# A change to a kernel

A Trainium2 kernel in raw Bass. Each change is traced through the code before it is run; then its result is given, and at the end why.

## The inputs

From the reference program:

~~~python
D_MODEL = 1024
BATCH = 1
SEQ = 128
DEPTH = 2
DEC_BATCH = 1
DEC_SEQ = 512
PAST_LEN = 128
GRID_W = 64
N_MIXERS = 2
N_MLA_LAYERS = (DEPTH + 1) // 2
N_NAT_LAYERS = DEPTH // 2
MLA_HEADS = 16
MLA_NOPE_DIM = 64
MLA_ROPE_DIM = 32
MLA_V_DIM = 64
MLA_Q_LORA = 384
MLA_KV_LORA = 256
MLA_IN_DIM = MLA_Q_LORA + MLA_KV_LORA + MLA_ROPE_DIM
MLA_SCALE = (MLA_NOPE_DIM + MLA_ROPE_DIM) ** -0.5
ROPE_THETA = 10000.0
NAT_HEADS = 16
NAT_HEAD_DIM = D_MODEL // NAT_HEADS
NAT_SCALE = NAT_HEAD_DIM ** -0.5
WIN_H = 8
WIN_W = 16
Q_COLS = WIN_W
K_COLS = 2 * WIN_W
N_COL_BLOCKS = GRID_W // Q_COLS
N_EXPERTS = 16
N_GROUPS = 4
EXPERTS_PER_GROUP = N_EXPERTS // N_GROUPS
TOPK_GROUPS = 1
TOP_K = 2
D_EXPERT = 256
Q_BLOCK = 128
NORM_EPS = 1e-6
NEG_INF = -1e30
kernel_name = 'hybrid_mla_natten_grouped_moe_diffusion_step'
~~~

The reference program's inputs, by name, type and shape:

~~~text
x_prompt: float32 [1, 128, 1024]
x_sample: float32 [1, 512, 1024]
cache_mla_ckv: float32 [1, 1, 128, 256]
cache_mla_krope: float32 [1, 1, 128, 32]
cache_nat_k: float32 [1, 1, 128, 16, 64]
cache_nat_v: float32 [1, 1, 128, 16, 64]
c: float32 [1, 1024]
c_ctx: float32 [1024]
w_ada: float32 [2, 1024, 6144]
b_ada: float32 [2, 6144]
norm_mix: float32 [2, 1024]
norm_ffn: float32 [2, 1024]
norm_final: float32 [1024]
mla_w_in: float32 [1, 1024, 672]
mla_q_norm: float32 [1, 384]
mla_w_uq: float32 [1, 384, 1536]
mla_kv_norm: float32 [1, 256]
mla_w_ukv: float32 [1, 256, 2048]
mla_w_o: float32 [1, 1024, 1024]
nat_w_qkv: float32 [1, 1024, 3072]
nat_rpb: float32 [1, 16, 15, 31]
nat_w_o: float32 [1, 1024, 1024]
w_router: float32 [1024, 16]
router_bias: float32 [16]
moe_w_gate: float32 [2, 16, 1024, 256]
moe_w_up: float32 [2, 16, 1024, 256]
moe_w_down: float32 [2, 16, 256, 1024]
~~~

## The kernel

This version passes the check below. Parts that the changes do not touch are left out, as marked.

~~~python
from contextlib import ExitStack
import numpy as np
import concourse.bass as bass
from concourse import mybir
F32 = mybir.dt.float32
I32 = mybir.dt.int32
U32 = mybir.dt.uint32
ALU = mybir.AluOpType
ACT = mybir.ActivationFunctionType
AXX = mybir.AxisListType.X
P = 128
D = 1024
KD = D // P
NT = 5
CTX = 4
TOK = NT * P
DEPTH = 2
# ... lines 18 to 23 left out
MLA_SCALE = float(QD) ** -0.5
# ... lines 25 to 35 left out
MAXT = E + XTILES
TILES = MAXT + 2
STAT = E - 1
# ... lines 39 to 53 left out
K_IOTA, K_LT, K_STEP, K_BASE, K_FIRST = 0, 128, 384, 388, 404
NK = 420
def constants():
# ... lines 57 to 83 left out
    k[:, K_IOTA:K_IOTA + P] = np.arange(1, P + 1)
# ... lines 85 to 89 left out
def build(nc, a, o):
    with ExitStack() as ctx:
        def sem(name):
            return ctx.enter_context(nc.semaphore(name))
# ... lines 94 to 99 left out
        R = sb("rows", 6 * D)
        BIG = sb("big", 20480)
# ... lines 102 to 109 left out
        rti = sb("slot_of", 6 * NT, P, U32)
# ... lines 111 to 118 left out
        def x_(t):
            return X[:, t * D:(t + 1) * D]
# ... lines 121 to 126 left out
        def big(off, n, k=None):
            assert off + n <= 20480
            v = BIG[:, off:off + n]
            return v if k is None else v.rearrange("p (k n) -> p k n", k=k)
        def bank(b, n=512, at=0):
            return PS[:, b * 512 + at:b * 512 + at + n]
# ... lines 133 to 165 left out
        yb = [big(13568 + i * D, D) for i in range(2)]
        grow = big(512, D)
        last_tok = big(1536, 15)
        moved_tok = big(1552, 13)
        last = big(1568, 26).rearrange("p (x n) -> p x n", x=2)
        moved = big(1600, 22).rearrange("p (x n) -> p x n", x=2)
        first_tok = big(1632, 1)
        tok_at, gate_at = info[:, 0:STAT], info[:, STAT:2 * STAT]
        place = big(9344, 2 * NT * P).rearrange("p (q n) -> p q n", n=P)
        in_tile = big(10624, 2 * NT * TILES).rearrange("p (q n) -> p q n", n=TILES)
        paid = big(10896, 4 * NT * TILES).rearrange("p (q x n) -> p q x n", x=2, n=TILES)
        vecs = big(7000, P)
        vecb = big(7128, P)
        lgT = [big(7040 + i * P, P) for i in range(2)]
        toep = BIG[0:H, 12416:12416 + 2 * ROWS * TOEP * ROWS].rearrange("h (v r d a) -> h v r d a", v=2, r=ROWS, a=ROWS)
# ... lines 181 to 186 stand in the diff
        pay2 = big(1920, NT)
        upto_M = [rt[:, MZ:MZ + E]] + [big(6400 + t * E, E) for t in range(NT - 1)]
        GU = [big(2304, 4096), big(15616, 4096), W[:, 0:4096], W[:, 4096:8192], HT[:, 0:4096]]
        DN = [W[:, 8192:10240], W[:, 10240:12288], R[:, 0:2048], R[:, 2048:4096]]
        gfin = HT[:, 4096:4096 + D]
        modD = nc.dram_tensor("modrows", [DEPTH, 2, 6 * D], F32).ap()
        toepD = nc.dram_tensor("toeplitz", [H, 2 * ROWS, TLEN], F32).ap()
        hD, xD = ([nc.dram_tensor(f"{n}rows{l}", [TOK + P, D], F32).ap() for l in range(DEPTH)] for n in "hx")
        s_const, s_x, s_vec, s_par, s_ck = (sem(n) for n in ("const_in", "x_in", "vec_in", "gains_and_router_in", "mlacache_in"))
        s_yz, s_toep, s_toepd, s_rows = (sem(n) for n in (
            "scratch_zeroed", "toep_built", "toep_stored", "bias_rows_and_rpb_in"))
        s_vt, s_vc, s_cond, s_sg = (sem(n) for n in ("vec_transposed", "vec_copied", "cond_ready", "cond_sigmoid"))
        s_dve, s_pool, s_act = sem("dve_chain"), sem("pool_chain"), sem("act_chain")
        NORMS = ("m0", "f0", "m1", "f1", "fin")
        n_sd, n_rs, n_ha, n_hd, n_tr, n_ta, n_td = (sem(f"norm_{n}") for n in (
            "sqrt", "rstd", "scaled", "h_dve", "transposed", "hT_act", "hT_dve"))
        n_st = sem("norm_stored")
# ... lines 204 to 214 left out
        x_rdy = sem("x_ready")
        r_ab = sem("rows_in")
        r_g = sem("gates_in")
        m_mm, m_b, m_cp, m_st, m_tr, m_md = (sem(f"ada_{n}") for n in ("products", "bias_in", "rows", "stored", "transposed", "columns"))
        w_in = [sem(f"w_in{i}") for i in range(5)]
        w_half = sem("w_in3_second_half")
        w_used = [sem(f"w_used{i}") for i in range(3)] + [None] * 2
        g_mm, g_ea, g_ed = (sem(f"products_{x}") for x in ("done", "taken_act", "taken_dve"))
# ... lines 223 to 225 left out
        l_sd, l_rs, l_n, l_tr, l_ta, l_td, l_rope, l_qr, k_rc = (sem(n) for n in (
            "lat_sqrt", "lat_rstd", "lat_normed", "lat_transposed", "lat_T_act", "lat_T_dve",
            "k_rope_ready", "q_rope_ready", "krope_copied"))
        a_s, a_mx, a_ex, a_ri, a_pt, a_pa, a_pd, a_pv, a_oc, a_o = (sem(f"att_{n}") for n in (
            "scores", "max", "exp", "rinv", "pT", "pT_act", "pT_dve", "pv", "oT_raw", "oT"))
        k_mm, k_ea, k_ed, q_mm, q_ea = (sem(n) for n in ("kT_done", "kT_act", "kT_dve", "qT_done", "qT_act"))
# ... lines 232 to 237 left out
        b_in = [sem(f"bias_in{i}") for i in range(4)]
        b_ok = sem("bias_masked")
        qk_mm, qk_ea, qk_ed = sem("qkT_done"), sem("qkT_act"), sem("qkT_dve")
        kc_in, kc_tr, kc_ta, kc_td = sem("natcache_in"), sem("kc_ko_transposed"), sem("kcT_kout_act"), sem("kcT_kout_dve")
        ko_out = sem("kout_stored")
        vs_in = sem("v_shifted")
        rr_lt, rr_lc, rr_lg, rr_sg, rr_m, rr_cnt, rr_tot, rr_tab, rr_hot, rr_info = (sem(n) for n in (
            "logitsT_parts", "logitsT_copied", "logits", "scores", "choice", "ranks", "choices_summed", "tile_table", "first_slots", "first_info"))
        u_in = [sem(f"expert_gateup_in{i}") for i in range(5)]
        d_in = [sem(f"expert_down_in{i}") for i in range(4)]
        DNS = (4, 4, 3, 3)
        e_gw, e_dw, e_gi, e_ys = ([[sem(f"moe{l}_{n}{i}") for i in range(2)] for l in range(DEPTH)] for n in (
            "gateup_in", "down_in", "rows_in", "y_stored"))
        e_tab, e_next = ([sem(f"moe{l}_{n}") for l in range(DEPTH)] for n in ("tables_ready", "last_tiles_moved"))
        c_in = [sem(f"x_back{t}") for t in range(NT)]
        (e_tr, e_ta, e_td, e_gu, e_sg, e_ga, e_ac, e_at, e_ae, e_dn, e_gr, e_yd) = (
            [sem(f"moe{l}_{n}") for l in range(DEPTH)] for n in (
# ... lines 255 to 260 stand in the diff
                 + [("ada", 0, j) for j in range(4, 12)] + [("wo0", 0, 0), ("wo0", 0, 1)] + [("ada", 1, j) for j in range(4)],
                 [("ada", 1, 4), ("qkv", 0, 4), ("qkv", 0, 5), ("ada", 1, 5), ("ada", 1, 6), ("ada", 1, 7)] + [("qkv", 0, 2), ("qkv", 0, 3)]
                 + [("ada", 1, 8), ("ada", 1, 9), ("qkv", 0, 0), ("ada", 1, 10), ("ada", 1, 11), ("qkv", 0, 1), ("wo1", 0, 0), ("wo1", 0, 1)]]
        SLOTS_ = [[0, 1, 2, 3, 0, 1, 2, 0, 2] + [0, 1] * 4 + [0, 1] + [2] * 4,
                  [4, 1, 2, 0, 0, 0, 1, 2, 0, 0, 1, 0, 0, 2, 0, 2]]
        def in_columns(i):
            return i % 12 < 4
        def col_rank(i):
            return i if i < 4 else i - 8
        def row_rank(i):
            return i - 4 if i < 12 else i - 8
        def ada_bank(i):
# ... lines 273 to 293 left out
        def _(sp):
# ... lines 295 to 324 left out
            for l in range(DEPTH):
# ... lines 326 to 348 left out
                sp.wait_ge(e_gi[l][1], 16)
# ... lines 350 to 353 left out
                sp.wait_ge(e_gi[l][0], 16)
# ... lines 355 to 371 left out
                trips = sp.value_load(rtx[0:1, 31:32], min_val=1, max_val=5)
                with sp.Fori(0, trips) as i:
                    free = sp.value_load(rtx[0:1, bass.ds(i + MAXT, 1)], min_val=11, max_val=21)
                    for j in range(2):
                        dn = sp.value_load(rtx[0:1, bass.ds(i * 2 + (STAT - 1 + j), 1)], min_val=0, max_val=E - 1)
                        gu = sp.value_load(rtx[0:1, bass.ds(i * 2 + (STAT + j), 1)], min_val=0, max_val=E - 1)
                        sp.wait_ge(e_dn[l], free + j)
                        sp.dma_start(DN[2 + j], a["down"][l][bass.ds(dn, 1)]).then_inc(e_dw[l][j], 16)
                        sp.wait_ge(e_gu[l], free + (j + 1))
                        sp.dma_start(GU[j], a["gu"][l][bass.ds(gu, 1)]).then_inc(e_gw[l][j], 16)
                sp.wait_ge(e_dn[l], trips * 2 + (STAT - 2))
                last = sp.value_load(rtx[0:1, bass.ds(trips * 2 + (STAT - 1), 1)], min_val=0, max_val=E - 1)
                sp.dma_start(DN[2], a["down"][l][bass.ds(last, 1)]).then_inc(e_dw[l][0], 16)
                if l == 0:
                    static_load(1, 1)
                    sp.wait_ge(c_in[2], 16)
                    for n in range(2, len(LOADS[1])):
# ... lines 389 to 395 stand in the diff
            sp.wait_ge(ko_out, 16)
        @block.gpsimd
        def _(pool):
            chain = [0]
            def link(ins):
                chain[0] += 1
                ins.then_inc(s_pool, 1)
                pool.wait_ge(s_pool, chain[0])
            def spread(dst, l, cond, m, sm):
                pool.dma_start(dst, bass.AP(modD.tensor, ((l * 2 + cond) * 48 + m) * P, [[0, P], [1, D]])).then_inc(sm, 16)
            def rows_in(s, l, m):
                for c in range(2):
# ... lines 408 to 431 left out
            for v, (d0, d1) in enumerate(((0, 31), (7, 23))):
                for r in range(ROWS):
                    ins = pool.tensor_scalar(toep[:, v, r, TOEP - 16 - d1:TOEP - 16 - d0, :], rpbr[:, 31 - d1:31 - d0, 7 - r:15 - r], -1.0, None, ALU.mult)
# ... lines 435 to 450 left out
            def rotate(src, dst, t, nh):
# ... lines 452 to 455 left out
                link(pool.tensor_tensor(tm[0], x1, cs, ALU.mult))
                link(pool.tensor_tensor(tm[1], x2, sn, ALU.mult))
                link(pool.tensor_tensor(tm[2], x1, sn, ALU.mult))
                link(pool.tensor_tensor(tm[3], x2, cs, ALU.mult))
                link(pool.tensor_tensor(dst[:, :, :, 0, :], tm[0], tm[1], ALU.subtract))
                return pool.tensor_tensor(dst[:, :, :, 1, :], tm[2], tm[3], ALU.add)
# ... lines 462 to 464 left out
                link(rotate(halves(lat[:, t, QL + KVL:IN_DIM], 1), halves(krw[:, t, :], 1), t, 1))
            pool.tensor_copy(krw[:, 5, :], lat[:, CTX, QL + KVL:IN_DIM]).then_inc(l_rope, 1)
            pool.wait_ge(l_n, 10)
            pool.dma_start(o["ckv"], lat[:, CTX, QL:QL + KVL]).then_inc(s_out, 16)
            pool.wait_ge(s_out, 32)
            pool.nop().then_inc(l_qr, 1)
            pool.wait_ge(g_ea, AT_EA["uq"] + 10)
            pool.wait_ge(g_ed, AT_ED["uq"] + 10)
            for t in range(4):
                v = q[:, t, :].rearrange("p (h n) -> p h n", h=H)[:, :, NOPE:QD].rearrange("p h (x f i) -> p h x f i", x=2, f=2)
                link(rotate(v, v, t, H))
            pool.nop().then_inc(l_qr, 1)
# ... lines 477 to 483 stand in the diff
                    pool.memset(biasb[i][:, :, 0:P], 0.0).then_inc(b_ok, 1)
                def bias_masks(h):
                    pool.wait_ge(b_in[h % 4], 48 * (h // 4 + 1) + 16)
                    for n, v in enumerate((0, 2)):
                        mask = const[:, C_MASK + n * LOCAL:C_MASK + (n + 1) * LOCAL]
                        b = biasb[h % 4][:, v, P:]
                        pool.tensor_tensor(b, b, mask, ALU.add).then_inc(b_ok, 1)
                for i in range(16, 24):
                    mod_rows(i)
                pool.wait_ge(kc_ta, 2)
                pool.wait_ge(kc_td, 2)
# ... lines 495 to 507 left out
            for l in range(DEPTH):
# ... lines 509 to 515 left out
                pool.dma_start(rk, a["const"][:, NCONST:]).then_inc(r_ab, 16)
                pool.wait_ge(x_rdy, hrow(s, NT))
                gates_in(s, l, 40)
                def rows_of(token, par):
                    pool.indirect_dma_start(gat[par], None, hD[l], bass.IndirectOffsetOnAxis(
                        ap=token.bitcast(U32), axis=0)).then_inc(e_gi[l][par], 16)
# ... lines 522 to 527 left out
                def add_rows(token, par):
                    pool.indirect_dma_start(xD[l], bass.IndirectOffsetOnAxis(ap=token.bitcast(U32), axis=0),
                                            yb[par], None, compute_op=ALU.add).then_inc(e_ys[l][par], 16)
                def last_token(n):
                    return last_tok[:, n:n + 1]
                def add_static(n):
                    pool.wait_ge(e_yd[l], n + 1)
                    if n:
                        pool.wait_ge(e_ys[l][(n - 1) % 2], 16 * ((n - 1) // 2 + 1))
                    add_rows(tok_at[:, n:n + 1], n % 2)
                for n in range(3, STAT + 2):
# ... lines 539 to 541 left out
                    rows_of(tok_at[:, n:n + 1] if n < STAT else last_token(n - STAT + 3), n % 2)
# ... lines 543 to 549 left out
                trips = pool.value_load(rtx[0:1, 31:32], min_val=1, max_val=5)
                with pool.Fori(0, trips) as i:
                    for par in range(2):
                        pool.wait_ge(e_gi[l][par], i * 16 + 16 * 8)
                        pool.wait_ge(e_ys[l][par], i * 16 + 16 * 7)
                    pool.nop().then_inc(e_gate, 1)
                    pool.tensor_copy(moved_tok, last_tok[:, 2:15]).then_inc(e_next[l], 1)
                    pool.wait_ge(e_next[l], i * 2 + 1)
                    pool.nop().then_inc(e_gate, 1)
                    pool.tensor_copy(last_tok[:, 0:13], moved_tok).then_inc(e_next[l], 1)
                    pool.wait_ge(e_next[l], i * 2 + 2)
                    pool.nop().then_inc(e_gate, 1)
                    for j in range(2):
                        pool.wait_ge(e_yd[l], i * 2 + (STAT + j))
                        pool.wait_ge(e_ys[l][1 - j], i * 16 + (112, 128)[j])
                        pool.nop().then_inc(e_gate, 1)
                        add_rows(last_token(j), j)
# ... lines 567 to 576 stand in the diff
                if w_used[w_slot(what, l, j)[0]] is not None:
                    pe.nop().then_inc(w_used[w_slot(what, l, j)[0]], 1)
            def transpose(dst, src, n=P):
                return pe.transpose(dst, src, const[0:n, C_ID:C_ID + n])
            def ada(l, j):
                i = l * 12 + (FRONT.index(j) if l * 12 + j < 4 else j)
                if i >= 2:
                    pe.wait_ge(m_cp, i if 4 <= i <= 16 else i - 1)
                if 13 <= i < 16:
                    pe.wait_ge(m_md, col_rank(i))
                slot = w_wait(pe, "ada", l, j)
                w = w_(slot, KD, 512)
# ... lines 589 to 673 left out
            def gemm_unit(name, u, n, ks, lhs, rhs, done=None):
# ... lines 675 to 918 left out
            def moe(l):
                trips = None
                def rows_T(par, gi):
                    pe.wait_ge(e_gi[l][par], gi)
# ... lines 923 to 933 left out
                def acts_T(ready):
                    pe.wait_ge(e_ac[l], ready)
# ... lines 936 to 938 left out
                def down(b, w_in_, w_ready, tiles, free, out=1):
                    pe.wait_ge(w_in_, w_ready)
                    pe.wait_ge(e_ae[l], tiles)
                    if free is not None:
                        pe.wait_ge(e_yd[l], free)
# ... lines 944 to 957 left out
                    acts_T(n + 1)
                pe.wait_ge(rr_tab, l + 1)
                trips = pe.value_load(rtx[0:1, 31:32], min_val=1, max_val=5)
                with pe.Fori(0, trips) as i:
                    rows_T(1, i * 16 + 16 * 8)
                    for j in range(2):
                        gateup(j, e_gw[l][j], i * 16 + 16, i * 2 + (STAT + 1 + j))
                        if j == 0:
                            rows_T(j, i * 16 + 16 * 8)
                        down(2 + j, e_dw[l][j], i * 16 + 16, i * 2 + (STAT + j), i * 2 + (STAT - 1 + j))
                        acts_T(i * 2 + (STAT + 1 + j))
                down(2, e_dw[l][0], trips * 16 + 16, trips * 2 + STAT, None, 3)
# ... lines 970 to 983 stand in the diff
                    wv.append(w_(w_wait(pe, "qkv", 0, 5), KD, 512))
                pe.wait_ge(n_ta, hcol("m1", t + 1))
                pe.wait_ge(n_td, hcol("m1", t + 1))
                v_unit(u)
                if u < 3:
                    x_transposes("m1", u + 2)
                if u in (5, 7, 9):
                    ada(1, 5 + (5, 7, 9).index(u))
                if u >= 8:
                    pe.wait_ge(g_mm, AT_MM["vproj"] + u + 1)
                    release("qkv", 0, u - 4)
            pe.wait_ge(kc_in, 32)
# ... lines 996 to 1071 left out
            pe.wait_ge(kc_ta, 2)
            pe.wait_ge(kc_td, 2)
            pe.wait_ge(g_ea, AT_EA["vproj"] + 5)
            pe.wait_ge(g_ed, AT_ED["vproj"] + 5)
            for w in range(NW + 3):
                if w < NW:
                    nat_scores(w)
                if w == 3:
                    pe.wait_ge(vs_in, 192)
                if 2 <= w < NW + 2:
                    nat_pT(w - 2)
                if w >= 3:
# ... lines 1084 to 1089 stand in the diff
            def link(ins):
                chain[0] += 1
                ins.then_inc(s_act, 1)
                act.wait_ge(s_act, chain[0])
            def rms(s, t):
                i = NORMS.index(s)
                ss, sd = (st[:, n + 5 * i:n + 5 * i + 5] for n in (0, 25))
                link(act.activation((HM if s == "m1" else HB)[t], x_(t), ACT.Square, accum_out=ss[:, t:t + 1]))
                act.activation(sd[:, t:t + 1], ss[:, t:t + 1], ACT.Sqrt, scale=1.0 / D, bias=const[:, C_EPS:C_EPS + 1]).then_inc(n_sd, 1)
            def warm(func):
                act.activation(st[:, 140:141], const[:, C_EPS:C_EPS + 1], func)
            def f_stage(l):
# ... lines 1102 to 1117 left out
                for t in range(NT):
# ... lines 1119 to 1127 left out
                    act.wait_ge(x_rdy, hrow(s, t + 1))
                    act.dma_start(xD[l][t * P:(t + 1) * P, :], x_(t)).then_inc(n_st, 16)
                    rms(s, t)
                    if 1 <= t < NT - 1:
                        scores(t - 1)
                        warm(ACT.Sqrt)
                warm(ACT.Sigmoid)
                store(NT - 1)
                columns(NT - 1)
                columns_2(NT - 1)
                parts(NT - 1)
                scores(NT - 1)
# ... lines 1140 to 1146 stand in the diff
                        act.wait_ge(n_ha, plain("fin", v + 1))
                        act.dma_start(o["y"][v * P:(v + 1) * P, :], HB[v]).then_inc(n_st, 16)
                act.wait_ge(n_st, stored("fin"))
            for t in range(NT):
                act.dma_start(x_(t), a["x"][t * P:(t + 1) * P, :]).then_inc(b_in[t] if t < 4 else s_x, 16)
            act.wait_ge(s_vc, 1)
            act.activation(st[:, 144:160], vecT[:, 0:16], ACT.Sigmoid).then_inc(s_sg, 1)
            act.wait_ge(s_const, 16)
            for t in range(NT + 1):
                if t < NT:
                    act.wait_ge(b_in[t] if t < 4 else s_x, 16)
                    rms("m0", t)
# ... lines 1159 to 1271 left out
            def moe(l):
                def rows_T(ready, b=3):
                    act.wait_ge(e_tr[l], ready)
                    act.activation(gatT[:, 0:4, :], bank(b).rearrange("p (c n) -> p c n", c=4), ACT.Copy).then_inc(e_ta[l], 1)
                def sigmoid(ready, free):
                    act.wait_ge(e_gu[l], ready)
                    if free is not None:
                        act.wait_ge(e_ga[l], free)
                    act.activation(sig, bank(0, DE), ACT.Sigmoid).then_inc(e_sg[l], 1)
                act.wait_ge(n_st, stored(f"f{l}"))
                rows_T(1, 4)
                for n in range(STAT):
                    sigmoid(n + 1, n or None)
                    if n < STAT - 1:
                        rows_T(n + 2)
                act.wait_ge(rr_tab, l + 1)
                trips = act.value_load(rtx[0:1, 31:32], min_val=1, max_val=5)
                with act.Fori(0, trips) as i:
                    rows_T(i * 2 + (STAT + 1))
                    for j in range(2):
                        sigmoid(i * 2 + (STAT + 1 + j), i * 2 + (STAT + j))
# ... lines 1293 to 1299 stand in the diff
                for t in range(NT):
                    act.dma_start(x_(t), xD[l][t * P:(t + 1) * P, :]).then_inc(c_in[t], 16)
            f_stage(0)
            moe(0)
            def v_out(u):
                act.wait_ge(g_mm, AT_MM["vproj"] + u + 1)
                t, j = WIN[u]
# ... lines 1307 to 1313 stand in the diff
                    act.wait_ge(n_tr, upto("m1", v + 1))
                    for k in range(4):
                        ins = act.activation(hT[:, k, v * P:(v + 1) * P], bank(2 * (v % 2), P, k * P), ACT.Identity,
                                             scale=mod[:, 1, v // CTX, k:k + 1], bias=mod[:, 0, v // CTX, k:k + 1])
                    ins.then_inc(n_ta, 1)
                if t == 3:
                    v_out(0)
            for u in (2, 4, 6, 8):
                v_out(u)
            act.wait_ge(kc_tr, 1)
            act.activation(kcT[:, 0:4, :], bank(0).rearrange("p (c n) -> p c n", c=4), ACT.Copy).then_inc(kc_ta, 1)
            for n in range(0, 16, 2):
# ... lines 1326 to 1352 left out
        def _(dve):
            chain = [0]
            def link(ins):
                chain[0] += 1
                ins.then_inc(s_dve, 1)
                dve.wait_ge(s_dve, chain[0])
            def tt(dst, x, y, op):
                return dve.tensor_tensor(dst, x, y, op)
            def rstd(s, t):
                i = NORMS.index(s)
                sd, rs = (st[:, n + 5 * i:n + 5 * i + 5] for n in (25, 50))
                dve.wait_ge(n_sd, upto(s, t + 1))
                dve.reciprocal(rs[:, t:t + 1], sd[:, t:t + 1]).then_inc(n_rs, 1)
# ... lines 1366 to 1372 stand in the diff
                    dve.wait_ge(n_rs, upto("fin", t + 1))
                    dve.scalar_tensor_tensor(out=HB[t], in0=x_(t), scalar=rs[:, t:t + 1], in1=gfin, op0=ALU.mult, op1=ALU.mult).then_inc(n_ha, 1)
            def mod_copy(i):
                dve.wait_ge(m_mm, i + 1)
                if col_rank(i) >= 1 and i != 12:
                    dve.wait_ge(m_tr, col_rank(i))
                if i == 12:
                    dve.wait_ge(m_st, 32 * 8)
                dve.tensor_copy(modrow[:, :], PS[:, ada_out_at(i):ada_out_at(i) + P]).then_inc(m_cp, 1)
            def mod_columns(i):
                l, j = divmod(i, 12)
                j = FRONT[j] if l == 0 else j
# ... lines 1385 to 1389 left out
                ins = tt(dst, src, vecT[:, at + 4 * j:at + 4 * j + 4].unsqueeze(1).to_broadcast([P, 2, 4]), ALU.add)
                if j >= 2:
                    link(ins)
                    gain = vecT[:, at + 16 + k0:at + 20 + k0].unsqueeze(1).to_broadcast([P, 2, 4])
                    ins = dve.scalar_tensor_tensor(out=dst, in0=dst, scalar=1.0, in1=gain, op0=ALU.add, op1=ALU.mult)
                ins.then_inc(m_md, 1)
            def ada_rows(i):
# ... lines 1397 to 1402 left out
                ins = tt(modrow[:, :], PS[:, ada_out_at(i):ada_out_at(i) + P], adab[:, 0:P], ALU.add)
                if i % 12 in (8, 9):
                    link(ins)
                    ins = dve.scalar_tensor_tensor(out=modrow[:, :], in0=modrow[:, :], scalar=1.0, in1=adab[:, P:2 * P], op0=ALU.add, op1=ALU.mult)
# ... lines 1407 to 1413 left out
            tt(condT[:, :].rearrange("p (k c) -> p c k", c=2), vecT[:, 0:16].rearrange("p (c k) -> p c k", c=2),
               st[:, 144:160].rearrange("p (c k) -> p c k", c=2), ALU.mult).then_inc(s_cond, 1)
            def x_scaled(t):
                rstd("m0", t)
                dve.wait_ge(n_rs, t + 1)
                dve.tensor_scalar(HB[t], x_(t), st[:, 50 + t:51 + t], None, ALU.mult).then_inc(n_ha, 1)
# ... lines 1420 to 1422 left out
            def modulated(ks):
                for c0, c1 in ((0, 256), (256, 512), (512, 640)):
                    for k in ks:
                        c = c0 // 512
                        h = hT[:, k, c0:c1]
                        ins = dve.tensor_scalar(h, h, mod[:, 1, c, k:k + 1], mod[:, 0, c, k:k + 1], ALU.mult, ALU.add)
# ... lines 1429 to 1463 left out
            def lat_norm(t):
# ... lines 1465 to 1471 left out
                for (c0, c1), i in (((0, QL), at), ((QL, QL + KVL), at + 1)):
                    dve.scalar_tensor_tensor(out=lat[:, t, c0:c1], in0=lat[:, t, c0:c1], scalar=st[:, i:i + 1],
                                             in1=latG[:, c0:c1], op0=ALU.mult, op1=ALU.mult).then_inc(l_n, 1)
# ... lines 1475 to 1477 left out
            def q_store(u):
                dve.wait_ge(g_mm, AT_MM["uq"] + u + 1)
                n, t = divmod(u, NT)
                dve.tensor_scalar(q[:, t, n * 384:(n + 1) * 384], bank(5, 384), MLA_SCALE, None, ALU.mult).then_inc(g_ed, 1)
# ... lines 1482 to 1527 left out
            def o_out(l, w):
# ... lines 1529 to 1532 left out
                tt(ot, ot, PS[:, RB:RB + P], ALU.mult).then_inc(a_o, 1)
# ... lines 1534 to 1554 left out
            def info_out(l):
                dve.wait_ge(rr_cnt, 8 * l + 6)
                dve.tensor_scalar(first_tok.bitcast(U32), bank(6, 1), const[:, C_SPARE:C_SPARE + 1], 2048.0, ALU.min, ALU.add).then_inc(rr_info, 1)
            def tables_out(l):
                dve.wait_ge(rr_cnt, 8 * l + 8)
                spare = const[:, C_SPARE:C_SPARE + 1]
                toks, gates = bank(6, TILES), bank(6, TILES, TILES)
                dve.tensor_scalar(tok_at.bitcast(U32), toks[:, 0:STAT], spare, 2048.0, ALU.min, ALU.add).then_inc(rr_info, 1)
                link(dve.tensor_copy(gate_at, gates[:, 0:STAT]))
                for at in (last_tok[:, 2:15], last[:, 0]):
                    dve.tensor_scalar(at.bitcast(U32), toks[:, STAT - 1:], spare, 2048.0, ALU.min, ALU.add)
                dve.tensor_copy(last[:, 1], gates[:, STAT - 1:]).then_inc(e_tab[l], 1)
            def f_stage(l):
# ... lines 1568 to 1575 left out
                hi, lo = rs_[:, 0:8], rs_[:, 8:16]
                g_a, g_b, g_c, gm = (rs_[:, 16 + 4 * n:20 + 4 * n] for n in range(4))
                key = rs_[:, 32:48]
                mx, km = rs_[:, 48:49], rs_[:, 49:50]
                u2 = rs_[:, 50:60].rearrange("p (t e) -> p t e", t=NT)
                sm = [rt[:, 920 + 5 * n:925 + 5 * n] for n in range(12)]
                ext, base = (rt[:, 1000 + 16 * n:1016 + 16 * n] for n in range(2))
                tx, cmp_, at = rt[0:1, 1100:1132], rt[0:1, 1140:1284], rt[:, 1290:1310]
                wide = big(2048, 256)
                first = rk[:, K_FIRST:K_FIRST + E]
# ... lines 1586 to 1589 left out
                def x_half(t, j):
                    u = 2 * t + j
                    dve.wait_ge(g_mm, AT_MM[f"wo{l}"] + u + 1)
                    tt(tmpw[j], bank(4 + j), row(4 + t // CTX)[:, j * 512:(j + 1) * 512], ALU.mult).then_inc(g_ed, 1)
                    dve.wait_ge(g_ed, AT_ED[f"wo{l}"] + u + 1)
                    xs = x_(t)[:, j * 512:(j + 1) * 512]
                    ins = tt(xs, xs, tmpw[j], ALU.add)
                    if j == 1:
                        ins.then_inc(x_rdy, 1)
                def h_rows(t):
# ... lines 1600 to 1603 left out
                    for j in range(2):
                        n = slice(j * 512, (j + 1) * 512)
                        link(dve.scalar_tensor_tensor(out=HB[t][:, n], in0=x_(t)[:, n], scalar=rs[:, t:t + 1], in1=row(t // CTX)[:, n],
                                                      op0=ALU.mult, op1=ALU.mult))
                        tt(HB[t][:, n], HB[t][:, n], row(2 + t // CTX)[:, n], ALU.add).then_inc(n_hd, 1)
# ... lines 1609 to 1611 left out
                def groups(t):
# ... lines 1613 to 1615 left out
                    link(tt(bi[:, t, :], sc[:, t, :], rt[:, 1320:1336], ALU.add))
                    b = bi[:, t, :].rearrange("p (g q j) -> p g q j", q=2, j=2)
                    h4, l4 = (v.rearrange("p (g q) -> p g q", q=2) for v in (hi, lo))
                    tt(h4, b[:, :, :, 0], b[:, :, :, 1], ALU.max)
                    link(tt(l4, b[:, :, :, 0], b[:, :, :, 1], ALU.min))
                    tt(g_a, h4[:, :, 0], h4[:, :, 1], ALU.max)
                    tt(g_b, h4[:, :, 0], h4[:, :, 1], ALU.min)
                    link(tt(g_c, l4[:, :, 0], l4[:, :, 1], ALU.max))
                    link(tt(g_b, g_b, g_c, ALU.max))
                    link(tt(g_a, g_a, g_b, ALU.add))
                def first_max(dst, v, n, minus):
                    link(reduce(mx, v, ALU.max))
                    link(dve.scalar_tensor_tensor(out=key[:, 0:n], in0=v, scalar=mx, in1=first[:, 0:n], op0=ALU.is_equal, op1=ALU.mult))
                    link(reduce(km, key[:, 0:n], ALU.max))
                    if minus:
                        link(dve.tensor_scalar(dst, first[:, 0:n], km, 1.0, ALU.is_equal, ALU.subtract))
                    else:
                        link(dve.tensor_scalar(dst, first[:, 0:n], km, None, ALU.is_equal))
                def choose(t):
                    first_max(gm, g_a, G4, True)
                    m = ms[:, t, :]
                    link(dve.scalar_tensor_tensor(out=m.rearrange("p (g j) -> p g j", j=4), in0=gm.unsqueeze(2).to_broadcast([P, G4, 4]), scalar=-NEG,
                                                  in1=bi[:, t, :].rearrange("p (g j) -> p g j", j=4), op0=ALU.mult, op1=ALU.add))
                    for c in range(2):
                        first_max(oh[c][:, t, :], m, E, False)
                        if c == 0:
                            link(dve.scalar_tensor_tensor(out=m, in0=oh[0][:, t, :], scalar=3 * NEG, in1=m, op0=ALU.mult, op1=ALU.add))
                    ins = tt(M[:, t, :], oh[0][:, t, :], oh[1][:, t, :], ALU.add)
                    if t in (0, NT - 1):
                        ins.then_inc(rr_m, 1)
                    else:
                        link(ins)
                        tt(upto_M[t], upto_M[t - 1], M[:, t, :], ALU.add).then_inc(rr_m, 1)
                def first_places(t):
                    dve.wait_ge(rr_cnt, 8 * l + max(t + 1, 2))
                    link(dve.scalar_tensor_tensor(out=u2[:, t], in0=rank[:, t, 0:2], scalar=1.0, in1=M[:, t, 0:2], op0=ALU.add, op1=ALU.mult))
                    dve.tensor_scalar(hot[0][:, t, :], rk[:, K_IOTA:K_IOTA + P], u2[:, t, 0:1], None, ALU.is_equal).then_inc(rr_hot, 1)
# ... lines 1653 to 1676 left out
                dve.tensor_scalar(pay2, const[:, C_TOK:C_TOK + NT], 2048.0, None, ALU.subtract)
# ... lines 1678 to 1680 left out
                for t in range(NT):
                    ins = dve.tensor_scalar(hot[1][:, t, :], rk[:, K_IOTA:K_IOTA + P], u2[:, t, 1:2], None, ALU.is_equal)
                ins.then_inc(rr_hot, 1)
                tt(upto_M[NT - 1], upto_M[NT - 2], M[:, NT - 1, :], ALU.add).then_inc(rr_tot, 1)
                link(tt(tm, oh[0], sc, ALU.mult))
                link(reduce(sm[4], tm, ALU.add))
                link(tt(tm, oh[1], sc, ALU.mult))
                link(reduce(sm[5], tm, ALU.add))
# ... lines 1689 to 1692 left out
                link(tt(sm[6], sm[4], sm[5], ALU.add))
                link(dve.reciprocal(sm[7], sm[6]))
                for c in range(2):
                    tt(sm[10 + c], sm[4 + c], sm[7], ALU.mult)
                dve.wait_ge(rr_cnt, 8 * l + 7)
                w3 = wide[:, 0:E * 4].rearrange("p (e j) -> p e j", j=4)
                link(tt(w3, total.unsqueeze(2).to_broadcast([P, E, 4]), rk[:, K_STEP:K_STEP + 4].unsqueeze(1).to_broadcast([P, E, 4]), ALU.is_gt))
                link(reduce(ext, w3, ALU.add))
                w4 = wide.rearrange("p (e f) -> p e f", f=E)
                link(tt(w4, rk[:, K_LT:K_LT + E * E].rearrange("p (e f) -> p e f", f=E), ext.unsqueeze(1).to_broadcast([P, E, E]), ALU.mult))
                link(reduce(base, w4, ALU.add))
                incl = rt[:, 1032:1048]
                tt(incl, base, ext, ALU.add)
                link(dve.scalar_tensor_tensor(out=base, in0=base, scalar=float(P), in1=rk[:, K_BASE:K_BASE + E], op0=ALU.mult, op1=ALU.add))
                link(dve.scalar_tensor_tensor(out=pos, in0=rank, scalar=float(P), in1=base.unsqueeze(1).to_broadcast([P, NT, E]),
                                              op0=ALU.is_ge, op1=ALU.mult))
                link(tt(pos, pos, rank, ALU.add))
                link(tt(pos, pos, const[:, C_E128:C_E128 + E].unsqueeze(1).to_broadcast([P, NT, E]), ALU.add))
                for c in range(2):
                    link(tt(tm, oh[c], pos, ALU.mult))
                    link(reduce(sm[8 + c], tm, ALU.add))
# ... lines 1714 to 1717 left out
                link(dve.tensor_scalar(at, rti[:, n:], 1.0, None, ALU.add))
                link(tt(in_tile, rk[:, K_IOTA:K_IOTA + TILES].unsqueeze(1).to_broadcast([P, n, TILES]),
                        at[:, 0:n].unsqueeze(2).to_broadcast([P, n, TILES]), ALU.is_equal))
                for c in range(2):
                    q = slice(c * NT, (c + 1) * NT)
                    tt(paid[:, q, 0], in_tile[:, q], pay2.unsqueeze(2).to_broadcast([P, NT, TILES]), ALU.mult)
                tt(paid[:, :, 1], in_tile, rt[:, 970:980].unsqueeze(2).to_broadcast([P, n, TILES]), ALU.mult)
                tt(place, rk[:, K_IOTA:K_IOTA + P].unsqueeze(1).to_broadcast([P, n, P]),
                   at[:, n:].unsqueeze(2).to_broadcast([P, n, P]), ALU.is_equal).then_inc(rr_hot, 1)
# ... lines 1727 to 1730 left out
                link(tt(cm, incl[0:1, :].unsqueeze(1).to_broadcast([1, XTILES, E]),
                        const[0:1, C_X9:C_X9 + XTILES].unsqueeze(2).to_broadcast([1, XTILES, E]), ALU.is_le))
                link(reduce(tx[:, E:MAXT], cm, ALU.add))
                link(dve.tensor_scalar(tx[:, E:MAXT], tx[:, E:MAXT], float(E - 1), None, ALU.min))
                link(dve.tensor_scalar(cmp_[:, 0:4], const[0:1, C_EVEN:C_EVEN + 4], incl[0:1, E - 1:E], None, ALU.is_le))
                link(reduce(cmp_[:, 4:5], cmp_[:, 0:4], ALU.add))
                link(dve.tensor_scalar(tx[:, 31:32], cmp_[:, 4:5], 1.0, None, ALU.add))
                dve.tensor_copy(rtx[:, :], tx).then_inc(rr_tab, 1)
            def moe(l):
                def rows_T(ready):
                    dve.wait_ge(e_tr[l], ready)
                    dve.tensor_copy(gatT[:, 4:8, :], bank(4).rearrange("p (c n) -> p c n", c=4)).then_inc(e_td[l], 1)
                def acts(gate, ready, free):
                    dve.wait_ge(e_sg[l], ready)
                    tt(sig, sig, bank(0, DE), ALU.mult).then_inc(e_ga[l], 1)
                    dve.wait_ge(e_ga[l], ready)
                    if free is not None:
                        dve.wait_ge(e_at[l], free)
                    dve.scalar_tensor_tensor(out=actv, in0=sig, scalar=gate, in1=bank(0, DE, DE),
                                             op0=ALU.mult, op1=ALU.mult).then_inc(e_ac[l], 1)
                def acts_T(ready):
                    dve.wait_ge(e_at[l], ready)
                    dve.tensor_copy(actT, bank(5, DE).rearrange("p (c n) -> p c n", c=2)).then_inc(e_ae[l], 1)
                def gate_rows(token, first, second):
                    tok = token.bitcast(U32)
                    dve.tensor_scalar(rs_[:, 120:121], tok, float(CTX * P), None, ALU.is_lt)
                    dve.tensor_scalar(rs_[:, 121:122], tok, float(CTX * P), None, ALU.is_ge).then_inc(e_gr[l], 1)
                    dve.wait_ge(e_gr[l], first)
# ... lines 1759 to 1771 stand in the diff
                    if n == 2:
                        dve.wait_ge(e_tab[l], 1)
                    acts(gate_at[:, n:n + 1], n + 1, n or None)
                    if n < STAT - 1:
                        rows_T(n + 2)
                    if n:
                        y_out(n, 3 * n, (n - 1) % 2, (n - 1) // 2 * 16 or None)
                    acts_T(n + 1)
                    if n < STAT - 1:
                        gate_rows(tok_at[:, n:n + 1], 3 * n + 1, 3 * n + 2)
                base = 3 * (STAT - 1)
                trips = dve.value_load(rtx[0:1, 31:32], min_val=1, max_val=5)
                with dve.Fori(0, trips) as i:
                    rows_T(i * 2 + (STAT + 1))
                    dve.wait_ge(e_gr[l], i * 8 + base)
                    gate_rows(last[:, 0, 0:1], i * 8 + (base + 1), i * 8 + (base + 2))
                    for j in range(2):
                        at = 1 + j
                        acts(last[:, 1, at:at + 1], i * 2 + (STAT + 1 + j), i * 2 + (STAT + j))
                        if j == 0:
                            rows_T(i * 2 + (STAT + 2))
                        acts_T(i * 2 + (STAT + 1 + j))
                        y_out(i * 2 + (STAT + j), i * 8 + (base + 3 + 3 * j), j, i * 16 + 16 * 7)
                        if j == 0:
                            gate_rows(last[:, 0, at:at + 1], i * 8 + (base + 4), i * 8 + (base + 5))
                    dve.wait_ge(e_gr[l], i * 8 + (base + 6))
                    dve.tensor_copy(moved, last[:, :, 2:13]).then_inc(e_gr[l], 1)
                    dve.wait_ge(e_gr[l], i * 8 + (base + 7))
# ... lines 1800 to 1813 stand in the diff
                    at = 50 + 5 * NORMS.index("m1") + t
                    dve.tensor_scalar(HM[t], x_(t), st[:, at:at + 1], None, ALU.mult).then_inc(n_ha, 1)
                if t == NT:
                    v_out(1)
                if t >= 1:
                    v = t - 1
                    dve.wait_ge(n_tr, upto("m1", v + 1))
                    for k in range(4, 8):
                        ins = dve.tensor_scalar(hT[:, k, v * P:(v + 1) * P], bank(2 * (v % 2) + 1, P, (k - 4) * P),
                                                mod[:, 1, v // CTX, k:k + 1], mod[:, 0, v // CTX, k:k + 1], ALU.mult, ALU.add)
                    ins.then_inc(n_td, 1)
            for n, u in enumerate((1, 3, 5, 7, 9)):
# ... lines 1826 to 1830 left out
            for n in range(16):
                if n % 2:
                    u = QK[n]
                    dve.wait_ge(qk_mm, n + 1)
                    if u < 8:
                        dve.tensor_scalar(qT[:, u, :], bank(0, 640), -NAT_SCALE, None, ALU.mult).then_inc(qk_ed, 1)
# ... lines 1837 to 1843 left out
            for w in range(NW + 3):
                if w < NW:
                    p, i = divmod(w, NT)
                    t = ORDER[i]
                    for par in range(2):
# ... lines 1849 to 1854 left out
                        if t < CTX:
# ... lines 1856 to 1861 left out
                            dve.tensor_tensor_reduce(out=Pn[w % 3][par].rearrange("p (k a) -> p k a", a=ROWS),
                                                     in0=bank(2 * (w % 2) + par, 384).rearrange("p (k a) -> p k a", a=ROWS), in1=bias,
                                                     scale=1.0, scalar=-3 * NEG, op0=ALU.add, op1=ALU.min, accum_out=neg).then_inc(a_mx, 1)
# ... lines 1865 to 1919 left out
    ins = {n[3:]: nc.dram_tensor(n, v.shape, F32, kind="ExternalInput").ap() for n, v in arrays.items()}
# ... lines 1921 to 1928 left out
~~~

## The check

Each version is built for the chip and then run in the instruction-level simulator with its race detector on. The run must end, and the outputs must be finite and agree with the reference within bounds. A version can fail by a data race, a semaphore race, a deadlock, NaN or inf, wrong values, a read of memory that it has not written, or a refusal by the build. The simulator fills memory that was never written with NaN and refuses most reads of bytes that still belong to an earlier tile.

## Change 1, to the kernel above

~~~diff
--- before.py
+++ after.py
@@ -181,6 +181,9 @@
         rpbs = BIG[0:H, 4500:4500 + 31 * 15].rearrange("h (d r) -> h d r", r=15)
         rpbr = rpbs[:, ::-1, :]
         zero = big(3400, D)
+        last_hot = big(2304, NT * P).rearrange("p (t n) -> p t n", t=NT)
+        def sum_bank(t):
+            return 2 if t % 2 else 4
         rk = big(0, NK)
         hot = [big(at, NT * P).rearrange("p (t n) -> p t n", t=NT) for at in (512, 1152)]
         rs_ = big(1792, 128)
@@ -255,6 +258,7 @@
                 "rowsT", "rowsT_act", "rowsT_dve", "gateup", "sigmoid", "silu", "acts", "actsT", "actsT_sbuf",
                 "down", "gate_rows", "y_rows"))
         s_out = sem("outputs")
+        e_hot, e_lr, x_ad = sem("last_tile_onehots_and_rows"), sem("last_tile_sums"), sem("residual_summed")
         e_gate = sem("gather_may_start")
         FRONT = (0, 2, 1, 3)
         LOADS = [[("ada", 0, j) for j in FRONT] + [("win", 0, 0), ("win", 0, 1), ("uq", 0, 0), ("uq", 0, 1), ("ukv", 0, 0)]
@@ -389,7 +393,7 @@
                         static_load(1, n)
                         if n == 8:
                             sp.wait_ge(s_toepd, 16)
-                            sp.wait_ge(c_in[NT - 1], 16)
+                            sp.wait_ge(x_ad, NT)
                             for h in range(4):
                                 bias_in_head(h)
             sp.wait_ge(s_out, 16 * 3)
@@ -477,7 +481,7 @@
             for i in range(4, 12):
                 mod_rows(i)
             def attention_1():
-                pool.wait_ge(c_in[NT - 1], 16)
+                pool.wait_ge(x_ad, NT)
                 pool.dma_start(kcr, a["natk"]).then_inc(kc_in, 16)
                 pool.dma_start(nvc, a["natv"]).then_inc(kc_in, 16)
                 for i in range(4):
@@ -567,10 +571,6 @@
                         pool.wait_ge(e_tr[l], i * 2 + (STAT + 1 + j))
                         pool.nop().then_inc(e_gate, 1)
                         rows_of(last_token(3 + j), 1 - j)
-                pool.wait_ge(e_yd[l], trips * 2 + STAT)
-                pool.wait_ge(e_ys[l][1], trips * 16 + 16 * 7)
-                pool.nop().then_inc(e_gate, 1)
-                add_rows(last_token(2), 0)
         @block.tensor
         def _(pe):
             def release(what, l=0, j=0):
@@ -970,14 +970,25 @@
                 pe.wait_ge(e_dn[l], trips * 2 + STAT)
                 pe.wait_ge(e_ta[l], trips * 2 + STAT)
                 pe.wait_ge(e_td[l], trips * 2 + STAT)
+            def last_rows(l):
+                pe.wait_ge(e_hot, (NT + 1) * (l + 1))
+                for t in range(NT):
+                    if t >= 2:
+                        pe.wait_ge(x_ad, NT * l + t - 1)
+                    for n in range(2):
+                        ins = pe.matmul(bank(sum_bank(t) + n), last_hot[:, t, :], yb[0][:, n * 512:(n + 1) * 512], start=True, stop=True)
+                    ins.then_inc(e_lr, 1)
             out_projection(0)
             moe(0)
             def v_unit(u):
                 t, j = WIN[u]
                 gemm_unit("vproj", u, 512, KD, lambda k: hT[:, k, t * P:(t + 1) * P], lambda k: wv[j][:, k, :])
             ada(1, 4)
+            last_rows(0)
             x_transposes("m1", 0)
+            pe.wait_ge(x_ad, NT - 1)
             x_transposes("m1", 1)
+            pe.wait_ge(x_ad, NT)
             wv = [w_(w_wait(pe, "qkv", 0, 4), KD, 512)]
             for u, (t, j) in enumerate(WIN):
                 if u == 2:
@@ -1084,6 +1095,7 @@
                     nat_pv(w - 3)
             out_projection(1)
             moe(1)
+            last_rows(1)
         @block.scalar
         def _(act):
             chain = [0]
@@ -1140,7 +1152,7 @@
             def norm_fin():
                 for t in range(NT + 2):
                     if t < NT:
-                        act.wait_ge(c_in[t], 32)
+                        act.wait_ge(x_ad, NT + t + 1)
                         rms("fin", t)
                     if t >= 2:
                         v = t - 2
@@ -1293,7 +1305,7 @@
                         if j == 0:
                             rows_T(i * 2 + (STAT + 2))
                 warm(ACT.Sqrt)
-                act.wait_ge(e_ys[l][0], trips * 16 + 16 * 8)
+                act.wait_ge(e_ys[l][0], trips * 16 + 16 * 7)
                 act.wait_ge(e_ys[l][1], trips * 16 + 16 * 7)
                 if l == 0:
                     act.wait_ge(m_mm, 17)
@@ -1307,7 +1319,7 @@
                 act.activation(nv[:, t, j * 512:(j + 1) * 512], bank(4), ACT.Copy).then_inc(g_ea, 1)
             for t in range(NT + 1):
                 if t < NT:
-                    act.wait_ge(c_in[t], 16)
+                    act.wait_ge(x_ad, t + 1)
                     rms("m1", t)
                 if t >= 1:
                     v = t - 1
@@ -1366,7 +1378,10 @@
             def norm_fin():
                 i = NORMS.index("fin")
                 rs = st[:, 50 + 5 * i:55 + 5 * i]
+                summed(1, 0)
                 for t in range(NT):
+                    if t < NT - 1:
+                        summed(1, t + 1)
                     rstd("fin", t)
                     if t == 0:
                         dve.wait_ge(r_ab, 80 * 2 + 16)
@@ -1759,13 +1774,13 @@
                     dve.tensor_scalar(grow, row(4), rs_[:, 120:121], None, ALU.mult).then_inc(e_gr[l], 1)
                     dve.wait_ge(e_gr[l], second)
                     dve.scalar_tensor_tensor(out=grow, in0=row(5), scalar=rs_[:, 121:122], in1=grow, op0=ALU.mult, op1=ALU.add).then_inc(e_gr[l], 1)
-                def y_out(ready, gates, par, free, b=1):
+                def y_out(ready, gates, par, free, b=1, done=e_yd[l]):
                     dve.wait_ge(e_dn[l], ready)
                     dve.wait_ge(e_gr[l], gates)
                     if free is not None:
                         dve.wait_ge(e_ys[l][par], free)
                     tt(yb[par][:, 0:512], bank(b), grow[:, 0:512], ALU.mult)
-                    tt(yb[par][:, 512:], bank(b + 1), grow[:, 512:], ALU.mult).then_inc(e_yd[l], 1)
+                    tt(yb[par][:, 512:], bank(b + 1), grow[:, 512:], ALU.mult).then_inc(done, 1)
                 dve.wait_ge(r_g, 32 * (2 * l + 2))
                 tables_out(l)
                 for n in range(STAT):
@@ -1800,14 +1815,29 @@
                     dve.tensor_copy(last[:, :, 0:11], moved).then_inc(e_gr[l], 1)
                 dve.wait_ge(e_gr[l], trips * 8 + base)
                 gate_rows(last[:, 0, 0:1], trips * 8 + (base + 1), trips * 8 + (base + 2))
-                y_out(trips * 2 + STAT, trips * 8 + (base + 3), 0, trips * 16 + 16 * 7, 3)
+                tok = last[:, 0, 0:1].bitcast(U32)
+                for t in range(NT):
+                    ins = dve.tensor_scalar(rs_[:, 122 + t:123 + t], tok, float(t * P - 1), None, ALU.subtract)
+                link(ins)
+                for t in range(NT):
+                    dve.tensor_scalar(last_hot[:, t, :], rk[:, K_IOTA:K_IOTA + P], rs_[:, 122 + t:123 + t], None, ALU.is_equal).then_inc(e_hot, 1)
+                y_out(trips * 2 + STAT, trips * 8 + (base + 3), 0, trips * 16 + 16 * 7, 3, e_hot)
+            def summed(l, t):
+                dve.wait_ge(c_in[t], 16 * (l + 1))
+                dve.wait_ge(e_lr, NT * l + t + 1)
+                x = x_(t)
+                tt(x[:, 0:512], x[:, 0:512], bank(sum_bank(t)), ALU.add)
+                tt(x[:, 512:], x[:, 512:], bank(sum_bank(t) + 1), ALU.add).then_inc(x_ad, 1)
             f_stage(0)
             moe(0)
             def v_out(u):
                 dve.wait_ge(g_mm, AT_MM["vproj"] + u + 1)
                 t, j = WIN[u]
                 dve.tensor_copy(nv[:, t, j * 512:(j + 1) * 512], bank(5)).then_inc(g_ed, 1)
+            summed(0, 0)
             for t in range(NT + 1):
+                if t < NT - 1:
+                    summed(0, t + 1)
                 if t < NT:
                     rstd("m1", t)
                     dve.wait_ge(n_rs, upto("m1", t + 1))
~~~

### Trace

1. The hunks in order.
- New `last_hot = big(2304, 640)`, columns 2304 to 2943, and `sum_bank`: banks 2,3 for odd t, 4,5 for even t.
- New semaphores `e_hot`, `e_lr`, `x_ad`.
- SP and Pool wait for `x_ad >= NT` instead of `c_in[NT-1] >= 16`.
- Pool loses the last scatter, with its waits on `e_yd` and `e_ys`.
- PE gains `last_rows` in both layers and two waits around `x_transposes("m1", 1)`.
- ACT's norms wait for `x_ad`; its reload waits for seven, not eight, fixed `e_ys[0]` counts.
- DVE builds five one-hots from `rs_[:, 122:127]`, sends the final `y_out` increment to `e_hot`, and adds `summed` before both norms.

2. Scatter counts. `add_static` covers n = 0..13, since the loop's first add waits for `e_yd >= STAT` = 15, tile 14. That gives seven adds per parity, plus one per trip per parity. With trips = 1 the values are 128 and 128, exactly `trips*16 + 16*7`. With trips = 5 they are 192. The old eighth count on parity 0 was the removed add, so the new ACT wait neither hangs nor lets the reload run before a remaining scatter.

3. Does anything still need the removed `e_yd` increment? The loop ends at `trips*2 + STAT - 1`: 16 for one trip. Pool's largest loop wait is `(trips-1)*2 + STAT + 1` = 16, and PE's `down` waits are lower. The final `down` has `free=None`. The only wait for 17 left with the Pool block.

4. Mathematics of the one-hots. `tok - (t*128 - 1)` equals tok - 128t + 1; K_IOTA holds 1..128. Token 0 at t = 0 gives 1, column 0; token 639 at t = 4 gives 128, column 127. The table decoding is `min(spare) + 2048` with payload C_TOK - 2048; an empty slot takes the spare value. The passing code's DRAM tensors have TOK + P rows, so spare tokens lie at 640 or above, giving at least 129 at t = 4, and match nothing. `matmul` computes lhsT.T @ rhs: partitions are tile slots in both operands, output rows are tokens. M = 128 and N = 512 fp32 fill one bank, which the Trainium skill's PSUM page sets as the limit.

5. Could an empty slot's y be NaN and poison every token through 0 times NaN? The spare rows' initialisation is among the left-out lines; the names `zero` and `scratch_zeroed` point to it, but no printed line shows which rows it fills. The printed lines show no NaN source.

6. Operands of the one-hots. `tok` is `last[:, 0, 0:1]`, last shifted by the `moved` copy that raises `e_gr` to `trips*8 + base`, which DVE waits for. The five subtracts end with `link(ins)`, so the scalars have landed; queue order on DVE covers the earlier four. `rs_` is 128 wide, so columns 122 to 126 fit, and gate_rows uses 120 and 121. The K_IOTA columns lie in `rk` at 0..419, below `grow` at 512.

7. `last_hot` lies inside `GU[0] = big(2304, 4096)`. Are its reads finished? The last `acts` waits for `e_sg >= trips*2 + STAT`, which ACT raises after `e_gu` reached the same value, and that count includes the preceding GU[0] `gateup(0)`. PE also waited for the last `e_gw[l][0]`, so SP's DMA has landed. SP issues exactly one GU[0] load per trip. Closed.

8. `yb[0]`. The final `y_out` waits for `e_ys[0] >= trips*16 + 112`, so the previous scatter has read it. Its second half increments `e_hot`: five one-hots plus one is 6, and PE waits for `(NT+1)*(l+1)` = 6, then 12. All increments come from one queue in order, so 6 cannot be reached without both y halves.

9. PSUM entry. The final y_out reads banks 3,4 before its `e_hot`; bank 5 (`acts_T`) and banks 1,2 (earlier y_out) are read earlier on DVE. ACT's bank 3 transposes are covered by PE's wait on `e_ta`. The output bank of `ada(1, 4)` is computed in left-out lines of `ada_bank`; no printed line puts it among 2..5.

10. PSUM reuse. t = 2 reuses 4,5 after x_ad 1, which is `summed(0,0)`; t = 3 reuses 2,3 after x_ad 2; t = 4 reuses 4,5 after x_ad 3. `x_transposes("m1", 0)` writes banks 0,1, untouched by the sums. `x_transposes("m1", 1)` writes 2,3 after x_ad 4, when t = 3 was read. V units use 4,5 after x_ad 5. No same-bank overlap between engines remains.

11. Does this close a cycle? DVE runs summed 0, then in trip 0 summed 1 and scale 0, in trip 1 summed 2 and scale 1, then waits for transpose 0. PE needs only x_ad 3 to finish `last_rows`, then does transpose 0. DVE trip 2 gives x_ad 4 before its wait for transpose 1; PE waits for 4 before that transpose. Trip 3 gives x_ad 5 before waiting for transpose 2, and PE wanted 5 only after transpose 1. ACT's norm t needs x_ad t+1, always raised before DVE's `rstd`. SP waits for x_ad only after load 8, and PE's first V weights are loads 1 and 2. No cycle.

12. Layer 1: `summed(1,0)`, then `summed(1,t+1)` before each `rstd`; PE waits for x_ad 6, 7, 8 at t = 2, 3, 4. The last ACT wait is NT + 5 = 10, the total. `c_in[t]` needs 32, two reloads. ACT reads x after x_ad; DVE rereads it after n_sd, hence after the sums landed. Closed.

13. Early norm writes. ACT now writes `HM[0]` or `HB[0]` after the first sum, while PE may still read `yb[0]` and `last_hot` for later t. Previously the whole MoE was over. The placement of HM and HB is in left-out lines, so overlap cannot be shown. SP's bias loads and Pool's cache loads wait for x_ad 5, which implies every `e_lr`.

14. Weighing. Counts, banks, shapes and token arithmetic agree in both layers. The riskiest access is the DVE write of `last_hot` over GU[0], closed by `dve.wait_ge(e_sg[l], ready)` in the last `acts`. What remains is the unprinted placement of HM and HB, with a data race as the alternative. The forecast is a pass.

Verdict before the run: it passes the check (chance of passing: 77 in 100).

### Result

The version failed with a data race.

~~~text
RaceCondition: Single-core race (core 0)
WRITE(big) without proper synchronization with prior op WRITE(big) that updates moe0_rows_in0 to 144, but this WRITE only waited on moe0_rows_in0 >= 128. The prior op is SDMA packets on SWDGE queue 0 (qPoolDynamic) engines 0,1,2,3,4,5,6,7,8,9,10,11,12,13,14,15 (#93 on engine 0).
Prior Instruction I-1003 :  PL DMACopy out=[dt.float32@big_set+7296:[[20480, 128], [1, 1024]]] in=[dt.float32@hrows0_set:[[1024, 768], [1, 1024]], dt.uint32@big_set+1540:[[20480, 128], [1, 1]], R[Pool_last_index_1001]] queue=qPoolDynamic mode=Copy oob_is_err=True cce_op=AluOpType.bypass single_packet=False ant_dge_precooked=False  update:S[moe0_rows_in0]+=16
Current Instruction I-8359 : ACT Activation wait:S[residual_summed]>=3 out=[dt.float32@big_set+7168:[[20480, 128], [1, 1024]], dt.float32@stats_set+12:[[160, 128], [1, 1]]] in=[dt.float32@resid_set+2048:[[5120, 128], [1, 1024]], 0, 1, 0] func=ActivationFunctionType.Square  update:S[act_chain]++1
~~~

## Trying a fix

An ACT `Square` writes `big` from column 7168 after `residual_summed` >= 3. An indirect gather into column 7296, whose increment brings `moe0_rows_in0` to 144, is known done only to 128. Its index, column 1540, is `last_token(4)`: most likely the final prefetch `rows_of(last_token(3 + j), 1 - j)` at j = 1, since one trip makes 128 + 16. PE never consumes it. The removed `add_rows(last_token(2), 0)` followed it on Pool's queue, so the old count on `e_ys[l][0]` covered its writes. The remaining scatters precede it; the last one follows the parity 1 gather, which therefore stays covered. A repair can count the parity 0 gather. Waiting before ACT's reloads covers every `x_ad` consumer, in both layers.

~~~diff
--- before.py
+++ after.py
@@ -1306,4 +1306,5 @@
                             rows_T(i * 2 + (STAT + 2))
                 warm(ACT.Sqrt)
+                act.wait_ge(e_gi[l][0], trips * 16 + 16 * 8)
                 act.wait_ge(e_ys[l][0], trips * 16 + 16 * 7)
                 act.wait_ge(e_ys[l][1], trips * 16 + 16 * 7)
~~~

The loop's waits imply 128 before trip 0, and each trip adds 16, so `trips * 16 + 16 * 8` is exactly the last gather and cannot hang if the left-out gathers fit that count. `c_in`, then `x_ad`, carry the order to ACT's and DVE's norm writes. The remaining risk is a later overlap hidden by this stop, such as `HB` over `yb[0]` or `last_hot` in the final norm. A pass is more likely than not. Chance of passing: 83 in 100.

The patched version passed the check.

The run confirms that the wait on `e_gi[l][0]` suffices and hangs in neither layer; the forecast's doubt about left-out gathers is settled. The patched version, not run on a chip, cures the fault and keeps the whole change. It gives up the overlap of ACT's reloads with that unused gather. A wait at the end of DVE's `moe`, before `summed`, would likely serve too; it was not tried.

## Why change 1 failed

With no drain or barrier between, a DMA whose result nobody uses still owns its destination until its own full count, or a later count that implies it, has been waited for. The Trainium skill's DMA page says that SWDGE increments come from all 16 engines and that each lands only after that engine's earlier writes; that is why the removed scatter had protected `gat[0]`. On a chip a late gather could overwrite norm rows, since nothing orders it. Such damage was not run.

The trace in hindsight. Step 2 tested the removed scatter only as a guard of the DRAM reload and closed the changed wait on count arithmetic. Step 3 looked only for consumers of `e_yd`. Neither asked which earlier DMAs the removed completion also covered.

Step 13 came nearest: it noted that norms now write `HM` earlier, but named only `yb[0]` and `last_hot` as live. Its claim that the whole MoE was previously over should have led to listing every DMA still in flight. Step 14 then ranked the closed `last_hot` access as riskiest, and its account of what remained left out the unwaited gather.

The printed loop shows the gap: PE's highest parity 0 wait is `(trips - 1) * 16 + 16 * 8`, one gather short of the total that the patched version waits for. The unwaited gather was visible, although the offsets that prove the overlap come from the message.

To carry over. When a change removes a DMA or lowers the wait on it, list the DMAs issued before it, and ask of each whether its own final total, or a later count that implies it, is still waited for before its buffer is used again. The removed completion may have been their only cover before the buffer's reuse.
